# A change to a kernel

A Trainium2 kernel in Tile. Each change is traced through the code before it is run; then its result is given, and at the end why.

## The inputs

From the reference program:

~~~python
D_MODEL = 1024
BATCH = 1
SEQ = 256
DEPTH = 2
N_Q_HEADS = 8
N_KV_HEADS = 2
HEAD_DIM = 128
Q_GROUP = N_Q_HEADS // N_KV_HEADS
ATTN_WIDTH = N_Q_HEADS * HEAD_DIM
KV_WIDTH = N_KV_HEADS * HEAD_DIM
ROPE_AXIS_DIM = HEAD_DIM // 2
ROPE_THETA = 10000.0
GRID_W = 64
Q_BLOCK = 128
LRU_WIDTH = D_MODEL
LRU_BLOCKS = 8
LRU_BLOCK_W = LRU_WIDTH // LRU_BLOCKS
CONV_WIDTH = 4
CONV_PAD_LEFT = 2
CONV_PAD_RIGHT = 1
LRU_C = 8.0
N_BRANCHES = 2
IN_WIDTH = ATTN_WIDTH + 2 * KV_WIDTH + 2 * LRU_WIDTH + N_BRANCHES * D_MODEL
D_FF = 2816
N_EXPERTS = 8
TOP_K = 2
EXPERT_FF = 3584
N_DENSE = (DEPTH + 1) // 2
N_MOE = DEPTH // 2
N_MOD = 6
NORM_EPS = 1e-6
kernel_name = "hybrid_rglru_gqa_axialrope_moe_encoder"
~~~

The reference program's inputs, by name, type and shape:

~~~text
x: float32 [1, 256, 1024]
c: float32 [1, 1024]
w_mod: float32 [2, 1024, 6144]
b_mod: float32 [2, 6144]
w_in: float32 [2, 1024, 5632]
q_norm_gain: float32 [2, 128]
k_norm_gain: float32 [2, 128]
conv_w: float32 [2, 4, 1024]
conv_b: float32 [2, 1024]
lru_w_a: float32 [2, 2, 8, 128, 128]
lru_b_a: float32 [2, 2, 1024]
lru_w_x: float32 [2, 2, 8, 128, 128]
lru_b_x: float32 [2, 2, 1024]
lru_lambda: float32 [2, 2, 1024]
w_o_attn: float32 [2, 1024, 1024]
w_o_lru: float32 [2, 1024, 1024]
w_out: float32 [2, 1024, 1024]
ffn_w_gate: float32 [1, 1024, 2816]
ffn_w_up: float32 [1, 1024, 2816]
ffn_w_down: float32 [1, 2816, 1024]
router_w: float32 [1, 1024, 8]
router_b: float32 [1, 8]
moe_w_gate: float32 [1, 8, 1024, 3584]
moe_w_up: float32 [1, 8, 1024, 3584]
moe_w_down: float32 [1, 8, 3584, 1024]
final_gain: float32 [1024]
~~~

## The kernel

This version passes the check below. Parts that the changes do not touch are left out, as marked.

~~~python
import contextlib
import numpy as np
import concourse.bass as bass
import concourse.tile as tile
from concourse import mybir
from concourse.bass import ds
F32 = mybir.dt.float32
F32R = mybir.dt.float32r
I32 = mybir.dt.int32
U32 = mybir.dt.uint32
AF = mybir.ActivationFunctionType
OP = mybir.AluOpType
AX = mybir.AxisListType
T = 256
D = 1024
ND = D // 128
# ... lines 17 to 19 left out
E_FF = 3584
# ... lines 21 to 27 left out
_ID, _IOTA = 0, 128
NC_ = 256
def trunk(tc, a, out, dbg=None):
# ... lines 31 to 33 left out
    wts = ctx.enter_context(tc.tile_pool(name="wts", bufs=1))
# ... lines 35 to 37 left out
    V, S, PE, G = nc.vector, nc.scalar, nc.tensor, nc.gpsimd
# ... lines 39 to 50 left out
    def buf(tag, shape, dt=F32, name=None):
        return act.tile(list(shape), dt, name=name or tag, tag=tag, bufs=BUFS.get(tag, 1))
    def big(name, dt=F32, shape=(128, ND, T)):
        return buf("big", shape, dt, name)
    def pm(name, shape):
        return psp.tile(shape, F32, name=name, tag="m", bufs=4)
    def pd(name, shape):
        return psp.tile(shape, F32, name=name, tag="d", bufs=4)
    def axpy(m, r, w):
        V.scalar_tensor_tensor(out=m, in0=r, scalar=w, in1=m, op0=OP.mult, op1=OP.add)
    def load(src, tag, q=None, halves=False):
        r = slot(tag)
        for c in ((slice(0, 1024), slice(1024, 2048)) if halves else (slice(0, 2048),)):
            (q or nc.sync).dma_start(out=r[:, c], in_=src[:, c])
        return r
    def split_act(hi, lo, src):
        S.copy(hi, src)
        V.tensor_tensor(out=lo, in0=src, in1=hi.bitcast(F32), op=OP.subtract)
    class Unit:
# ... lines 70 to 73 left out
        def __init__(self, src, mm_hi, mm_lo, post=None):
            self.src, self.mm_hi, self.mm_lo, self.post = src, mm_hi, mm_lo, post
    ON_V, ON_G = [(V, 0, 2048)], [(G, 0, 2048)]
    BOTH = [(V, 0, 1408), (G, 1408, 2048)]
    HALVES = [(V, 0, 704), (G, 704, 1024), (V, 1024, 1728), (G, 1728, 2048)]
    class Run:
        def __init__(self, units, raw, wl, nxt=(), carry=((), {}, {}), engs=None, extra={}):
            self.units, self.tag, self.wl, self.nxt, self.engs, self.extra = units, raw, wl, nxt, engs or (ON_V,), extra
            self.la = len(SLOTS[wl]) - 1
            self.pe_at, self.ev_at, self.on, self.last_at = {}, {}, {}, {}
            self.raw, self.hi, self.lo = list(carry[0]), dict(carry[1]), dict(carry[2])
            self.i = 0
        def total(self):
            return len(self.units) + len(self.nxt)
        def carry(self):
            n = len(self.units)
            return (self.raw[n:],) + tuple({j - n: v for j, v in d.items() if j >= n} for d in (self.hi, self.lo))
        def at(self, u, pe=None, ev=None):
            if pe:
                self.pe_at.setdefault(u, []).append(pe)
            if ev:
                self.ev_at.setdefault(u, []).append(ev)
        def defer(self, pe=None, ev=None, d=1):
            self.at(self.i + d, pe, ev)
        def place(self, j):
            return j - sum(x < j for x in self.extra)
        def ahead(self, i):
            n = len(self.raw)
            while n in self.extra or self.place(n) < self.place(i + self.la + 1) + len(SLOTS[self.tag]):
                n += 1
            return n
        def loads(self, upto):
            while len(self.raw) < min(upto, self.total()):
                j, n = len(self.raw), len(self.units)
                src = self.units[j].src if j < n else self.nxt[j - n]
                if j in self.extra:
                    nc.sync.dma_start(out=self.extra[j], in_=src)
                    self.raw.append(self.extra[j])
                else:
                    self.raw.append(load(src, self.tag, halves=self.halves(j)))
        def halves(self, j):
            return j < len(self.units) and self.units[j].halves
        def make_hi(self, j):
            if j < self.total() and j not in self.hi:
                self.hi[j] = slot("wh")
                for c in ((slice(0, 1024), slice(1024, 2048)) if self.halves(j) else (slice(0, 2048),)):
                    S.copy(self.hi[j][:, c], self.raw[j][:, c])
        def make_lo(self, j):
            if j < self.total() and j not in self.lo:
                self.lo[j] = slot(self.wl)
                for eng, c0, c1 in self.on.get(j, HALVES if self.halves(j) else self.engs[j % len(self.engs)]):
                    eng.tensor_tensor(out=self.lo[j][:, c0:c1], in0=self.raw[j][:, c0:c1],
                                      in1=self.hi[j][:, c0:c1].bitcast(F32), op=OP.subtract)
# ... lines 127 to 132 left out
        def go(self, upto=None):
            upto = len(self.units) if upto is None else upto
            while self.i < upto:
# ... lines 136 to 149 left out
                for f in self.pe_at.pop(i, []):
# ... lines 151 to 154 left out
                for f in self.ev_at.pop(i, []) + self.last_at.pop(i, []):
# ... lines 156 to 161 left out
    xT = act.tile([128, ND, T], F32, name="xT", tag="xT", bufs=1)
# ... lines 163 to 167 left out
    ident = con[:, _ID:_ID + 128]
    iota = con[:, _IOTA:_IOTA + 128]
    crow = act.tile([128, D], F32, name="crow", tag="row", bufs=1)
    modc = [cst.tile([128, 48], F32, name=f"modc{l}") for l in range(2)]
    class Mod:
        def __init__(self, l, i):
            self.l, self.i = l, i
            self.c = modc[l][:, 4 * i:4 * i + 4]
            self.r = [None, None]
        def load1(self, hv, q=None, tag="mod", halves=False):
            self.r[hv] = load(a["w_mod"][self.l, self.i, hv], tag, q, halves)
        def cols(self, j):
            return self.r[j // 2][:, (j % 2) * D:(j % 2 + 1) * D], self.c[:, j:j + 1]
        def sum(self, j):
            r, c = self.cols(j)
            V.scalar_tensor_tensor(out=r, in0=r, scalar=1.0, in1=crow, op0=OP.mult, op1=OP.mult, accum_out=c)
        def mul(self, j):
            r, c = self.cols(j)
            G.tensor_tensor(out=r, in0=r, in1=crow, op=OP.mult)
        def add(self, j):
            r, c = self.cols(j)
# ... lines 189 to 196 left out
    def mod_task(run, u0, m, n, tag="mod"):
        run.at(u0 - 1, ev=lambda: m.load1(0, G, tag))
        if tag != "mod1":
            run.at(u0 - 1, ev=lambda: m.load1(1, G, tag))
# ... lines 201 to 203 left out
        if tag == "mod1":
            run.at(u0 + 2, ev=lambda: m.load1(1, G, tag))
# ... lines 206 to 210 left out
    def rsqrt(y, x, scale, eng=V, tag="rq"):
        n = x.shape[1]
        m = buf(tag + "m", [128, 8])[:, 0:n]
        u = buf(tag + "u", [128, 8])[:, 0:n]
        V.tensor_scalar(m, x, scale, EPS, op0=OP.mult, op1=OP.add)
        yi = y.bitcast(I32)
        V.tensor_scalar(yi, m.bitcast(I32), 1, None, op0=OP.logical_shift_right)
        V.tensor_scalar(yi, yi, -1.0, float(0x5f3759df), op0=OP.mult, op1=OP.add)
        for _ in range(3):
# ... lines 220 to 227 left out
    class Norm:
        def __init__(self, bank=pd, rw=None):
            self.p, self.bank, self.rw, self.begun = None, bank, rw, False
        def square(self, f):
            sq = buf("t1k", [128, T], name="sq")
            S.activation(sq, xT[:, f, :], AF.Square)
            return sq
        def pair(self, f):
            sq = buf("t2k", [128, 2, T], name="sq2")
            S.activation(sq, xT[:, f:f + 2, :], AF.Square)
            return sq
        def mm(self, o, lhsT, rhs, last):
            if self.p is None:
                self.p = self.bank("ssq", [128, 9, 2])
            PE.matmul(o(self.p), lhsT, rhs, start=not self.begun, stop=last, skip_group_check=True)
            self.begun = True
        def sums(self, sq, last=False):
# ... lines 245 to 262 left out
        def scale(self, bank):
            self.root()
            dg = buf("t1k", [128, 2, 128], name="dg")
            V.tensor_tensor(out=dg, in0=ident[:, None, :].to_broadcast([128, 2, 128]),
                            in1=self.rs[:, :, None].to_broadcast([128, 2, 128]), op=OP.mult)
            self.rb = bank("rb", [128, T])
            PE.matmul(self.rb, ones, dg.rearrange("p t n -> p (t n)"), start=True, stop=True)
        def split(self, l, sh, sc):
            self.hh, self.hl = big("hh", F32R), big("hl", F32R)
            self.part(l, sh, sc, range(ND), 9)()
            return self.hh, self.hl
        def part(self, l, sh, sc, fs, late=4, room=None):
            prev = []
            def low():
                f, h = prev.pop(0)
# ... lines 278 to 282 left out
            for f in fs:
                if room is None and f % 2 == 0:
                    two = buf("t2k", [128, 2, T], name="h")
                h = room[:, f, :] if room is not None else two[:, f % 2, :]
# ... lines 287 to 293 left out
    def unit_T(src, x, use, last=False, new=False):
        st = {}
        kw = dict(skip_group_check=True)
        def part(fs, w, parts, first):
            w = w.rearrange("p (k f) -> p k f", k=ND)
            for k in range(ND):
                for f in fs:
                    for v, xv in enumerate(parts):
                        PE.matmul(st["p"][f][:, 0, :], w[:, k, f * 128:(f + 1) * 128], xv[:, k, :],
                                  start=(f == fs[0] and k == 0 and v == 0 and first), stop=(not first and k == ND - 1), **kw)
        def mm_hi(w):
            st["w"] = w
            if last:
                st["p"] = [pm("gt", [128, 1, T]), pm("gt", [128, 1, T])]
            else:
                p = pm("gt", [128, 2, T])
# ... lines 310 to 328 left out
    def units_tok(src, x, use):
        st = {}
        def half(hv):
            def go(w, parts, first, last):
                for kk in range(4):
                    for t in range(2):
                        for v, xv in enumerate(parts):
                            PE.matmul(st["p"][t], xv[:, 4 * hv + kk, t * 128:(t + 1) * 128], w[:, kk * 512:(kk + 1) * 512],
                                      start=(first and kk == 0 and v == 0), stop=(last and kk == 3))
            def mm_hi(w):
                if hv == 0:
                    st["p"] = [pm("gk", [128, 512]) for _ in range(2)]
# ... lines 341 to 346 left out
    def mixer(l, nrm, run, U):
# ... lines 348 to 350 left out
        units = run.units
        def h():
            return M["hh"], M["hl"]
        def tiny():
            lam = vec[:, vb + _LAM:vb + _LAM + 16]
            sp = buf("rt", [128, 6, 16], name="sp")
# ... lines 357 to 375 left out
        def tables():
            cs = buf("t2k", [128, 2, 256], name="cs")
            gn = buf("t1k", [128, 2, 128], name="gn")
# ... lines 379 to 382 left out
            for g in range(2):
                for t in range(2):
                    ts = slice(t * 128, (t + 1) * 128)
# ... lines 386 to 391 left out
        def use_xr(b):
            def use(p):
                if b == 0:
                    M["xc"] = buf("big2", [128, ND, T], name="xc")
                xr = buf("t1k", [128, T], name="xr")
                S.copy(xr, p[:, 1, :])
# ... lines 398 to 407 left out
        def lru(hf, u_load, u_gate, u_root, u_scan):
# ... lines 409 to 412 left out
            def gate_pe(e, j):
                def go():
                    p = K["p", e, j] = pd("gate", [128, 2, T])
                    for g in range(2):
                        PE.matmul(p[:, g, :], K["w"][:, g, e, j, :], M["xc"][:, n0 + j, :], start=True, stop=True)
                return go
            def gate_ev(e, j):
                def go():
                    if j == 0:
                        tri = big("tri", F32, (128, 2, 4, T))
# ... lines 423 to 431 left out
                    if j == 3:
                        xc = M["xc"][:, n0:n0 + 4, :]
                        G.tensor_tensor(out=ti, in0=ti, in1=xc, op=OP.mult)
                        G.tensor_tensor(out=ti, in0=ti, in1=xc, op=OP.add)
# ... lines 436 to 441 left out
            def scan(e):
                def go():
                    tr, ti, la = K[e]
                    if hf == 0 and e == 0:
                        M["hs"] = big("hs")
# ... lines 447 to 454 left out
                    else:
                        V.tensor_tensor_scan(out=tr.rearrange("p n t -> p (n t)")[:, ::-1], data0=af[:, ::-1],
                                             data1=uf[:, ::-1], initial=0.0, op0=OP.mult, op1=OP.add)
                        G.tensor_tensor(out=hs, in0=hs, in1=tr, op=OP.add)
# ... lines 459 to 469 left out
        def rope(p, n, g, t, ss):
            sq = buf("t2k", [128, n, 128], name="qsq")
            o = buf("t2k", [128, n, 128], name="qr")
            u = buf("t2k", [128, n, 128], name="qu")
            ts = slice(t * 128, (t + 1) * 128)
# ... lines 475 to 480 left out
            V.tensor_tensor(out=o, in0=p3, in1=tab[:, g, 0, ts][:, None, :].to_broadcast([128, n, 128]), op=OP.mult)
            for s in range(2):
                V.tensor_tensor(out=u5[:, :, :, s, :], in0=p5[:, :, :, 1 - s, :],
                                in1=s4[:, :, s, :][:, None, :, :].to_broadcast([128, n, 2, 32]), op=OP.mult)
            G.tensor_tensor(out=o, in0=o, in1=u, op=OP.add)
            V.tensor_reduce(out=ss, in_=sq, axis=AX.X, op=OP.add)
            return o
        def use_kv(p):
# ... lines 489 to 493 left out
            for t in range(2):
                os.append(rope(p[t][:, 0:256], 2, 1, t, sm[:, 2 * t:2 * t + 2]))
                S.copy(M["vt"][:, t, :], p[t][:, 256:512])
            rk = buf("rsk", [128, 4])
            rsqrt(rk, sm, 1.0 / 128, G, "rp")
            for t in range(2):
                G.tensor_tensor(out=os[t], in0=os[t], in1=rk[:, 2 * t:2 * t + 2][:, :, None].to_broadcast([128, 2, 128]), op=OP.mult)
            def pe():
                M["kp"] = pd("kTp", [128, 2, T])
                for t in range(2):
                    for g in range(2):
                        PE.transpose(M["kp"][:, g, t * 128:(t + 1) * 128], os[t][:, g, :], ident)
            run.defer(pe, lambda: S.copy(M["kT"], M["kp"]), d=2)
        def use_q(c):
            def use(p):
                if c == 0:
                    M["qT"] = big("qT")
                sq = buf("smq", [128, 2, 4])
                def one(t):
                    o = rope(p[t], 4, 0, t, sq[:, t, :])
                    P = {}
                    def pe():
                        P["p"] = pd("qTp", [128, 4, 128])
                        for j in range(4):
                            PE.transpose(P["p"][:, j, :], o[:, j, :], ident)
                    def ev():
                        S.copy(M["qT"][:, 4 * c:4 * c + 4, t * 128:(t + 1) * 128], P["p"])
                        if t == 1:
                            r = M["rq", c] = buf("rsq", [128, 8])
                            rsqrt(r, sq.rearrange("p t h -> p (t h)"), 1.0 / 128, G, "rp")
                            G.tensor_scalar(r, r, 128.0 ** -0.5, None, op0=OP.mult)
                    run.defer(pe, ev, d=2)
                one(0)
                run.defer(ev=lambda: one(1))
            return use
        def heads(h0, u):
# ... lines 530 to 532 left out
            def scores():
                for n in hs:
                    H["s", n] = pd("score", [128, 2, T])
                    for t in range(2):
                        PE.matmul(H["s", n][:, t, :], M["qT"][:, h0 + n, t * 128:(t + 1) * 128], M["kT"][:, g, :],
                                  start=True, stop=True)
            def softmax():
                sc = buf("sc", [128, 3, 2, 2])
                rq = M["rq", c].rearrange("p (t h) -> p t h", t=2)[:, :, h0 % 4:h0 % 4 + 2]
                for n in hs:
                    V.tensor_reduce(out=sc[:, 0, :, n], in_=H["s", n], axis=AX.X, op=OP.max)
                V.scalar_tensor_tensor(out=sc[:, 1], in0=sc[:, 0], scalar=-1.0, in1=rq, op0=OP.mult, op1=OP.mult)
                for n in hs:
                    pr = H["p", n] = buf("t2k", [128, 2, T], name="pr")
# ... lines 547 to 553 left out
                G.tensor_tensor(out=p, in0=p, in1=sc[:, 2, :, 1:2].to_broadcast([128, 2, T]), op=OP.mult)
            def turn_pe():
                for n in hs:
                    H["t", n] = pm("prT", [128, 2, T])
                    for t in range(2):
                        for k in range(2):
                            PE.transpose(H["t", n][:, k, t * 128:(t + 1) * 128],
                                         H["p", n][:, t, k * 128:(k + 1) * 128], ident)
            def turn_ev():
                for n in hs:
                    H["pT", n] = buf("t2k", [128, 2, T], name="pT")
                    S.copy(H["pT", n], H["t", n])
            def values_pe():
                H["y"] = pd("yat", [128, 2, T])
                for n in hs:
                    for k in range(2):
                        PE.matmul(H["y"][:, n, :], M["vt"][:, k, g * 128:(g + 1) * 128], H["pT", n][:, k, :],
                                  start=(k == 0), stop=(k == 1))
            def values_ev():
                if h0 == 0:
                    M["ah"], M["al"] = big("ah", F32R), buf("big2", [128, ND, T], F32R, "al")
# ... lines 575 to 578 left out
        def use_gate(n, b):
            def use(p):
                if b == 0:
                    M[n] = big(n)
                S.activation(M[n][:, 2 * b:2 * b + 2, :], p, AF.Tanh, scale=0.5)
            return use
        def use_xg(b):
            def use(p):
                if b == 0:
                    M["yh"], M["yl"] = big("yh", F32R), big("yl", F32R)
                fs = slice(2 * b, 2 * b + 2)
                ge = buf("t2k", [128, 2, T], name="ge")
# ... lines 591 to 599 left out
        def use_oattn(b):
            def use(p):
                if b == 0:
                    M["mh"], M["ml"] = big("mh", F32R), big("ml", F32R)
                fs = slice(2 * b, 2 * b + 2)
# ... lines 605 to 609 left out
        n2 = Norm(rw=(lambda: R["rw"]) if l else None)
        def use_out(b):
            sq = [None, None]
            def one(p, j):
                f = 2 * b + j
                V.scalar_tensor_tensor(out=xT[:, f, :], in0=p, scalar=modcol(l, 2, f),
                                       in1=xT[:, f, :], op0=OP.mult, op1=OP.add)
# ... lines 617 to 623 left out
            def use(p):
                one(p[:, 0, :], 0)
                one(p[:, 1, :], 1)
# ... lines 627 to 629 left out
                else:
                    G.tensor_tensor(out=M["sq"], in0=M["sq"], in1=s2, op=OP.add)
                if b == 2:
                    G.tensor_tensor(out=M["sq"][:, 0, :], in0=M["sq"][:, 0, :], in1=M["sq"][:, 1, :], op=OP.add)
                run.defer(pe, d=0)
            def use_last(p, j):
                one(p[:, 0, :], j)
# ... lines 637 to 652 left out
        def pre():
            if l:
                nrm.scale(pd)
                nrm.split(1, 0, 1)
            M["hh"], M["hl"] = nrm.hh, nrm.hl
        units[U].pre = pre
# ... lines 659 to 677 left out
    def ffn(nrm, run, U):
        M = {}
        NB = D_FF // 256
        units = run.units
        n1 = Norm(pm)
# ... lines 683 to 688 left out
        def use_up(b):
            def use(p):
                sg = buf("t2k", [128, 2, T], name="sg")
                Ah, Al = (buf("t2k", [128, 2, T], F32R, "A" + v) for v in "hl")
# ... lines 693 to 695 left out
                M["A", b] = Ah, Al
            return use
        def unit_down(b):
            st = {}
            last = b == NB - 1
            def go(v, w, i, dt):
                PE.matmul(M["dac"][dt // 2][:, dt % 2, :], w[:, i * D + dt * 128:i * D + (dt + 1) * 128],
                          M["A", b][v][:, i, :], start=(v == 0 and not st.get("lo") and b == 0 and i == 0 and dt % 2 == 0),
                          stop=(last and i == 1 and bool(st.get("lo"))), skip_group_check=True)
            def mm_hi(w):
                if b == 0:
                    M["dac"] = [pd("dacc", [128, 2, T]) for _ in range(4)]
# ... lines 708 to 752 left out
        def pre():
            nrm.scale(pd)
            M["hh"], M["hl"] = nrm.split(0, 3, 4)
        units[U].pre = pre
# ... lines 757 to 759 left out
    NF = E_FF // 512
    PAIR = 12 * NF
    BLOCKS = NE // 2 * PAIR
    def steps_of(names):
        return [(t[0], t[1], int(t[2:]), b) for t in names for b in range(2 if t[1] == "i" else 1)]
    TOGETHER = ["Ai0", "Bi0"]
    for s_ in range(1, NF):
        TOGETHER += [f"Ai{s_}", f"Ad{s_ - 1}", f"Bi{s_}", f"Bd{s_ - 1}"]
    TOGETHER[-1:] = [f"Ad{NF - 1}", f"Bd{NF - 2}", f"Bd{NF - 1}"]
    TOGETHER = steps_of(TOGETHER)
    ALONE = ["Ai0"]
    for s_ in range(1, NF):
# ... lines 772 to 777 stand in the diff
    def in_order(g):
        X, *u = TOGETHER[g % PAIR // 2]
        return block(2 * (g // PAIR) + (X == "B"), *u, g % 2)
    def ring(g):
        return R["ring"][g % R["size"]]
    def fetch_moe(upto):
        while R["n"] < min(upto, BLOCKS):
            nc.sync.dma_start(out=ring(R["n"]), in_=in_order(R["n"]))
            R["n"] += 1
    def router_dve():
        rw = vec[:, _VR:_VR + 64].rearrange("p (k e) -> p k e", k=ND)
        t = buf("t1k", [128, 8, 8], name="rwt")
        c = buf("rwc", [128, 8])
        V.tensor_tensor(out=t.rearrange("p e k -> p k e"), in0=rw,
                        in1=modc[1][:, 24:32][:, :, None].to_broadcast([128, 8, 8]), op=OP.mult)
        V.tensor_reduce(out=c, in_=t, axis=AX.X, op=OP.add)
        V.tensor_tensor(out=rw, in0=rw, in1=modc[1][:, 32:40][:, :, None].to_broadcast([128, 8, 8]), op=OP.mult)
        R["rw"] = rw
        R["c"] = c
    def router_pe():
        R["p"] = pd("rbias", [128, 8])
        PE.matmul(R["p"], ones, R["c"], start=True, stop=True)
    def router_ev():
        R["b"] = buf("rb", [128, 8])
        V.tensor_tensor(out=R["b"], in0=R["p"], in1=rbrow, op=OP.add)
    def begin0():
        tri = buf("t1k", [128, 128], name="tri")
        nc.sync.dma_start(out=tri, in_=a["tri"])
# ... lines 806 to 811 stand in the diff
    def begin():
        R["ring"] += raws[:3] + [place3(F32)]
        fetch_moe(7)
    def begin2():
        R["acc"] = big("acc", F32, (128, 2, D))
        R["rows"] = {(t, 0): to_rows(t, 0) for t in range(2)}
        for t in range(2):
            V.tensor_copy(R["acc"][:, t, 0:512], R["rows"][t, 0])
    def to_rows(t, q):
        p = pm("rows", [128, 4, 128])
        for j in range(4):
            PE.transpose(p[:, j, :], xT[:, 4 * q + j, t * 128:(t + 1) * 128], ident)
        return p.rearrange("p a b -> p (a b)")
    def moe(nrm):
        tri, all1 = R["tri"][:, 0:128], R["tri"][:, 128:256]
        acc, th = R["acc"], big("th", F32, (128, 2, D))
        for t in range(2):
            R["rows"][t, 1] = to_rows(t, 1)
        for n in ("wh0", "wh1", "wh2", "wl0", "wl1"):
            R["ring"].append(wts.tile([128, 2048], F32, name=n + "r", tag=n, bufs=1))
        R["ring"] += [big("ring", F32, (128, 2048)) for _ in range(2)]
        R["ring"].append(buf("big2", [128, 2048], F32, "ring2"))
        assert len(R["ring"]) == R["size"]
        fetch_moe(R["size"])
        nrm.root()
        for q in range(2):
            for t in range(2):
                S.activation(th[:, t, q * 512:(q + 1) * 512], R["rows"][t, q], AF.Identity, scale=nrm.rs[:, t:t + 1])
        for t in range(2):
            S.copy(acc[:, t, 512:], R["rows"][t, 1])
        lg = buf("lg", [128, 2, 8])
        rt = buf("rt", [128, 2, 8, 8])
        mx, sel, cw, pos, m1, pos2 = (rt[:, :, j, :] for j in range(6))
# ... lines 845 to 847 left out
        def f1(t):
            V.scalar_tensor_tensor(out=lg[:, t, :], in0=nrm.p[:, 0:8, t], scalar=nrm.rs[:, t:t + 1], in1=R["b"],
# ... lines 850 to 856 left out
        def f5(t):
            V.tensor_scalar(sel[:, t, :], iota[:, 0:8], fx[:, t, 0:1], None, op0=OP.is_equal)
            V.tensor_scalar(m1[:, t, :], iota[:, 0:8], fx[:, t, 1:2], None, op0=OP.is_equal)
        tmr = R["tri"][:, 256:272].rearrange("p (t e) -> p t e", t=2)
# ... lines 861 to 865 left out
        pp = pd("posp", [128, 3, 8])
        PE.matmul(pp[:, 0, :], tri, tmr[:, 0, :], start=True, stop=True)
        PE.matmul(pp[:, 1, :], all1, tmr[:, 0, :], start=True, stop=False)
        PE.matmul(pp[:, 1, :], tri, tmr[:, 1, :], start=False, stop=True)
        PE.matmul(pp[:, 2, :], all1, tmr[:, 0, :], start=True, stop=False)
        PE.matmul(pp[:, 2, :], all1, tmr[:, 1, :], start=False, stop=True)
        V.tensor_tensor(out=pw[:, :, 1:2], in0=mx[:, :, 1:2], in1=mx[:, :, 0:1], op=OP.subtract)
        S.activation(pw[:, :, 1:2], pw[:, :, 1:2], AF.Exp)
        S.activation(buf("sqt", [128, 1]), eps, AF.Silu)
        ci = buf("ci", [128, 8], I32)
        V.scalar_tensor_tensor(out=pos, in0=pp[:, 0:2, :], scalar=1.0, in1=tmr.bitcast(F32), op0=OP.add, op1=OP.mult)
        V.tensor_scalar(pos, pos, -1.0, None, op0=OP.add)
# ... lines 878 to 884 stand in the diff
                V.tensor_scalar(oh[:, t, :], iota, (pos2 if second else pos)[:, t, e:e + 1], None, op0=OP.is_equal)
            return oh
        def gather(oh, x, q):
            p = pm("gat", [128, 4, 128])
            for j in range(4):
                k = 4 * q + j
                for t in range(2):
                    PE.matmul(p[:, j, :], th[:, t, k * 128:(k + 1) * 128], oh[:, t, :], start=(t == 0), stop=(t == 1))
            def ev():
                for j in range(4):
# ... lines 895 to 903 left out
        class Flow:
            def __init__(self):
                self.units, self.pe_at, self.ev_at, self.i = [], {}, {}, 0
            def at(self, u, pe=None, ev=None):
                if pe:
                    self.pe_at.setdefault(u, []).append(pe)
                if ev:
                    self.ev_at.setdefault(u, []).append(ev)
            def defer(self, pe=None, ev=None, d=1):
                self.at(self.i + d, pe, ev)
            def gather(self, u, e, x, second=False):
                st = {}
                self.at(u, ev=lambda: st.update(o=pick(e, second)))
                for q in range(2):
                    self.at(u + 1 + q, lambda q=q: st.update({q: gather(st["o"], x, q)}), lambda q=q: st[q]())
            def go(self, raw):
                for i, u in enumerate(self.units):
                    self.i = i
                    u(raw(i))
                    for f in self.pe_at.pop(i, []) + self.ev_at.pop(i, []):
# ... lines 924 to 966 stand in the diff
                else:
                    self.flow.defer(pe, ev)
# ... lines 969 to 989 stand in the diff
                        for t in range(2):
                            PE.transpose(p[:, t, :], ow[:, t].rearrange("p r s -> p (r s)"), ident)
                        S.copy(Sw[:, place + g], p)
# ... lines 993 to 1008 stand in the diff
                    cc = slice(c * 512, (c + 1) * 512)
                    V.tensor_tensor(out=acc[:, t, cc], in0=acc[:, t, cc], in1=p[c], op=OP.add)
                    if self.e == NE - 1:
                        finish(t, c)
            def end(self):
                self.rows()
                p = [self.scatter(t, pm) for t in range(2)]
                for t in range(2):
                    self.add(t, p[t])
        fs = buf("fs", [128, 2, 2])
        fgrow = th[:, 0, :]
        def finish(t, c):
            cc = slice(c * 512, (c + 1) * 512)
            S.activation(buf("t2k", [128, 512], name="fsq"), acc[:, t, cc], AF.Square, accum_out=fs[:, t, c:c + 1])
            if c == 0:
                G.tensor_tensor(out=acc[:, t, cc], in0=acc[:, t, cc], in1=fgrow[:, cc], op=OP.mult)
        def gate_row(flow):
            dg = {}
            def diag(q):
                dg[q] = [buf("t1k", [128, 2, 128], name="dg") for _ in range(2)]
                for j in range(4):
                    V.tensor_scalar(dg[q][j // 2][:, j % 2, :], ident, modcol(1, 5, 4 * q + j), None, op0=OP.mult)
            def pe(q):
                if q == 0:
                    dg["p"] = pm("g2", [128, 4, 128])
                for j in range(4):
                    PE.matmul(dg["p"][64 * q:64 * q + 64, j, :], ones[:, 0:64], dg[q][j // 2][:, j % 2, :],
                              start=True, stop=True)
            for q in range(2):
# ... lines 1038 to 1051 stand in the diff
            if p + 1 < NE // 2:
                f.gather(12, 2 * p + 2, x_of(2 * p + 2))
                f.gather(18, 2 * p + 3, x_of(2 * p + 3))
            else:
                f.at(4, ev=lambda: nc.sync.dma_start(out=fgrow, in_=a["final_gain"][None, :].partition_broadcast(128)))
# ... lines 1057 to 1063 stand in the diff
                f.at(last + 1 + t, lambda t=t: st.update({t: A.scatter(t, pm)}), lambda t=t: A.add(t, st[t]))
            base, size = PAIR * p, R["size"]
            def raw(i):
                fetch_moe(base + 2 * i + size)
                return [ring(base + 2 * i + h) for h in range(2)]
            f.go(raw)
            fetch_moe(base + PAIR + size)
# ... lines 1071 to 1077 stand in the diff
                for q in range(2):
                    gather(o, xbig[:, e % 2], q)()
            f.at(ALONE.index(("A", "d", NF - 3, 0)), X.backs(0))
            st = {"n": 0}
            def raw(i):
                while st["n"] < min(2 * i + R["size"], 2 * len(ALONE)):
                    nc.sync.dma_start(out=ring(base + st["n"]), in_=block(e, *ALONE[st["n"] // 2][1:], st["n"] % 2))
                    st["n"] += 1
                return [ring(base + 2 * i + h) for h in range(2)]
            f.go(raw)
            X.end()
        def general(p, groups):
# ... lines 1090 to 1096 stand in the diff
            if p + 1 < NE // 2:
                for e in (2 * p + 2, 2 * p + 3):
                    o = pick(e)
                    for q in range(2):
                        gather(o, x_of(e), q)()
            else:
                nc.sync.dma_start(out=fgrow, in_=a["final_gain"][None, :].partition_broadcast(128))
# ... lines 1104 to 1133 stand in the diff
        V.tensor_scalar(pw[:, :, 0:1], pw[:, :, 1:2], 1.0, None, op0=OP.add)
        V.reciprocal(pw[:, :, 0:1], pw[:, :, 0:1])
        V.tensor_tensor(out=pw[:, :, 1:2], in0=pw[:, :, 1:2], in1=pw[:, :, 0:1], op=OP.mult)
        for t in range(2):
            V.tensor_scalar(cw[:, t, :], sel[:, t, :], pw[:, t, 0:1], None, op0=OP.mult)
            V.scalar_tensor_tensor(out=cw[:, t, :], in0=m1[:, t, :], scalar=pw[:, t, 1:2], in1=cw[:, t, :],
                                   op0=OP.mult, op1=OP.add)
        for p in range(NE // 2):
            n0 = R["n"]
# ... lines 1143 to 1159 stand in the diff
        fr.root(ss)
        for t in range(2):
            to = out[0, t * 128:(t + 1) * 128, :]
            S.activation(acc[:, t, 0:512], acc[:, t, 0:512], AF.Identity, scale=fr.rs[:, t:t + 1])
            nc.sync.dma_start(out=to[:, 0:512], in_=acc[:, t, 0:512])
            V.scalar_tensor_tensor(out=acc[:, t, 512:], in0=acc[:, t, 512:], scalar=fr.rs[:, t:t + 1], in1=fgrow[:, 512:],
                                   op0=OP.mult, op1=OP.mult)
            nc.sync.dma_start(out=to[:, 512:], in_=acc[:, t, 512:])
    nc.sync.dma_start(out=crow, in_=a["c"].partition_broadcast(128))
    start = [Mod(0, i) for i in range(4)]
# ... lines 1170 to 1174 left out
    n1 = Norm(pm)
# ... lines 1176 to 1179 left out
    for n, (u, k, tag) in enumerate(MODS):
        mod_task(run, u, Mod(0, 4 + n), k, tag)
    for n, (l, i) in enumerate([(0, 10), (0, 11), (1, 0), (1, 1), (1, 2), (1, 3), (1, 4), (1, 5)]):
        mod_task(run, MIX + 1 + 4 * n - (n == 7), Mod(l, i), 3)
    for n, (u, k, tag) in enumerate(MODS):
        mod_task(run, MIX + FFN + u, Mod(1, 6 + n), k, tag)
    n1.hh, n1.hl = big("hh", F32R), big("hl", F32R)
    c0, c1, c2, c3 = (start[i] for i in (0, 2, 1, 3))
# ... lines 1188 to 1195 left out
    for j in range(4):
        c0.sum(j)
# ... lines 1198 to 1200 left out
    run.units[0].halves = True
    run.loads(1)
    c0.done()
    c1.done()
    sq = big("sq")
    S.activation(sq, xT, AF.Square)
    G.tensor_tensor(out=sq[:, 0:4, :], in0=sq[:, 0:4, :], in1=sq[:, 4:8, :], op=OP.add)
# ... lines 1208 to 1213 left out
    n1.scale(pm)
# ... lines 1215 to 1223 left out
    run.on[0] = [(G, 0, 1024), (G, 1024, 2048)]
# ... lines 1225 to 1245 left out
def _by_cols(w):
    b = w.shape[:-2]
    w = w.reshape(b + (ND, 128, w.shape[-1] // 256, 256))
    return np.ascontiguousarray(np.moveaxis(w, -2, -4).swapaxes(-3, -2)).reshape(b + (-1, 128, 2048))
def _by_depth(w):
    b = w.shape[:-2]
    w = w.reshape(b + (2, 4, 128, w.shape[-1] // 512, 512))
    return np.ascontiguousarray(np.moveaxis(w, -2, -5).swapaxes(-3, -2)).reshape(b + (-1, 2, 128, 2048))
def _by_depth_n(w):
    b = w.shape[:-2]
    w = w.reshape(b + (-1, 4, 128, 2, 512))
    return np.ascontiguousarray(np.moveaxis(w, -2, -4).swapaxes(-3, -2)).reshape(b + (-1, 2, 128, 2048))
def _by_rows(w):
    b = w.shape[:-2]
    w = w.reshape(b + (w.shape[-2] // 256, 2, 128, D))
# ... lines 1261 to 1264 left out
def _layout(inputs):
# ... lines 1266 to 1285 left out
    arrays["vecs"] = np.concatenate(parts, axis=1)
# ... lines 1287 to 1292 left out
    pos = np.arange(T)
    inv = np.exp(np.float32(-np.log(10000.0)) * (np.float32(2.0) * np.arange(32, dtype=np.float32) / np.float32(64))).astype(np.float32)
    ang = np.stack([(pos // GRID_W).astype(np.float32)[:, None] * inv, (pos % GRID_W).astype(np.float32)[:, None] * inv], 1)
# ... lines 1296 to 1301 left out
def kernel(**inputs):
# ... lines 1303 to 1306 left out
    aps = {n: nc.dram_tensor(f"in_{n}_dram", v.shape, mybir.dt.from_np(v.dtype), kind="ExternalInput").ap()
# ... lines 1308 to 1313 left out
~~~

## The check

Each version is built for the chip and then run in the instruction-level simulator with its race detector on. The run must end, and the outputs must be finite and agree with the reference within bounds. A version can fail by a data race, a semaphore race, a deadlock, NaN or inf, wrong values, a read of memory that it has not written, or a refusal by the build. The simulator fills memory that was never written with NaN and refuses most reads of bytes that still belong to an earlier tile. Tile gives a tile its slot at its first write; tiles of one tag take their slots in the order in which the code first writes them, while other ready work may be reordered; a deadlock over slots is found when the kernel is built.

## Change 1, to the kernel above

~~~diff
--- before.py
+++ after.py
@@ -772,6 +772,8 @@
         ALONE += [f"Ai{s_}", f"Ad{s_ - 1}"]
     ALONE = steps_of(ALONE + [f"Ad{NF - 1}"])
     assert 2 * len(TOGETHER) == PAIR and 4 * len(ALONE) == PAIR
+    WAYS = [(2, 2), (3, 2), (4, 2), (5, 1), (6, 2)]
+    NW = len(WAYS)
     R = {"ring": [], "n": 0}
     def block(e, kind, s, b, i):
         return a[("moe_w_gate", "moe_w_up")[i]][e, 2 * s + b] if kind == "i" else a["moe_w_down"][e, s, i]
@@ -806,6 +808,12 @@
         R["tri"] = buf("t2k", [128, 272], F32R, name="trir")
         G.tensor_copy(R["tri"][:, 0:128], tri)
         G.tensor_copy(R["tri"][:, 128:256], ones)
+        wy = R["ways"] = buf("wy", [128, 3, NW + 1])
+        for i, (qa, qb) in enumerate(WAYS):
+            for j, v in enumerate((32.0 * qa, 32.0 * qb, float(i))):
+                G.memset(wy[:, j, i:i + 1], v)
+        for j, v in enumerate((512.0, 512.0, float(NW))):
+            G.memset(wy[:, j, NW:], v)
         R["ring"] += raws[4:]
         R["size"] = 15
         fetch_moe(3)
@@ -878,7 +886,8 @@
         xs = [big("xs", F32, (128, 2, ND, 128)) for _ in range(2)]
         xbig = act.tile([128, 2, ND, 128], F32, name="xbig", tag="xT", bufs=1)
         Sw = big("Sw", F32, (128, 4, 2, 128))
-        g2h = act.tile([128, 512], F32, name="g2h", tag="row", bufs=1)
+        g2 = act.tile([128, 768], F32, name="g2h", tag="row", bufs=1)
+        g2h, g2q = g2[:, 0:512], g2[:, 512:768]
         def pick(e, second=False):
             oh = buf("t1k", [128, 2, 128], name="oh")
             for t in range(2):
@@ -924,43 +933,55 @@
                         f()
                 assert not self.pe_at and not self.ev_at
         class Expert:
-            def __init__(self, e, n, flow):
-                self.e, self.n, self.flow = e, n, flow
+            def __init__(self, e, q, flow):
+                self.e, self.flow = e, flow
+                self.size = [64] * (q // 2) + [32] * (q % 2)
+                self.n = len(self.size)
                 self.E, self.A, self.Y = {}, {}, None
             def x(self, g, k):
                 x = x_of(self.e) if g < 2 else xbig[:, self.e % 2]
-                return x[:, k, g % 2 * 64:g % 2 * 64 + 64]
+                return x[:, k, g % 2 * 64:g % 2 * 64 + self.size[g]]
+            def cols(self, g):
+                return 8 * self.size[g]
+            def places(self, g):
+                z, n = self.size[g], self.cols(g)
+                return [(slice(z * i, z * i + z), i * n // 512, slice(i * n % 512, i * n % 512 + n)) for i in range(128 // z)]
             def unit(self, kind, s, b):
                 return (lambda raw: self.unit_in(s, b, raw)) if kind == "i" else lambda raw: self.unit_down(s, b, raw)
             def unit_in(self, s, b, raw):
                 w = [r.rearrange("p (k f) -> p k f", k=4) for r in raw]
                 if b == 0:
-                    self.E[s] = [pm("egu", [128, 512]) for _ in range(self.n)]
+                    self.E[s] = [pm("egu", [128, self.cols(g)]) for g in range(self.n)]
                 for kk in range(4):
                     k = 4 * b + kk
                     for g in range(self.n):
-                        for m in range(2):
-                            PE.matmul(self.E[s][g][64 * m:64 * m + 64, :], self.x(g, k), w[m][:, kk, :],
+                        for h, m, cc in self.places(g):
+                            PE.matmul(self.E[s][g][h, :], self.x(g, k), w[m][:, kk, cc],
                                       start=(k == 0), stop=(k == ND - 1))
                 if b == 1:
                     self.flow.defer(ev=lambda: self.silu(s), d=0)
             def silu(self, s):
                 As, pt = [], []
-                for E in self.E.pop(s):
-                    A = buf("t2k", [64, 512], name="A")
+                for g, E in enumerate(self.E.pop(s)):
+                    A = buf("t2k", [64, self.cols(g)], name="A")
                     S.activation(A, E[0:64, :], AF.Silu)
                     V.tensor_tensor(out=A, in0=A, in1=E[64:128, :], op=OP.mult)
                     As.append(A)
                 at = self.A[s] = buf("t4k", [128, self.n, 4, 64], name="AT")
                 def pe():
                     for A in As:
-                        p = pm("aT", [128, 4, 64])
-                        for j in range(4):
+                        nj = A.shape[1] // 128
+                        p = pm("aT", [128, nj, 64])
+                        for j in range(nj):
                             PE.transpose(p[:, j, :], A[:, j * 128:(j + 1) * 128], ident[0:64, 0:64])
                         pt.append(p)
                 def ev():
                     for g, p in enumerate(pt):
-                        S.copy(at[:, g], p)
+                        if self.size[g] == 64:
+                            S.copy(at[:, g], p)
+                        else:
+                            S.copy(at[:, g, :, 0:32].rearrange("p (h j) s -> p j h s", h=2),
+                                   p.rearrange("p j (h s) -> p j h s", h=2))
                 if self.n > 3:
                     pe()
                     ev()
@@ -969,21 +990,22 @@
             def unit_down(self, s, b, raw):
                 w = [r.rearrange("p (j n) -> p j n", j=4) for r in raw]
                 if s == 0:
-                    self.Y = [pd("Y", [128, 512]) for _ in range(self.n)]
+                    self.Y = [pd("Y", [128, self.cols(g)]) for g in range(self.n)]
                 for j in range(4):
                     for g in range(self.n):
-                        for c in range(2):
-                            PE.matmul(self.Y[g][64 * c:64 * c + 64, :], self.A[s][:, g, j, :], w[c][:, j, :],
+                        for h, c, cc in self.places(g):
+                            PE.matmul(self.Y[g][h, :], self.A[s][:, g, j, 0:self.size[g]], w[c][:, j, cc],
                                       start=(s == 0 and j == 0), stop=(s == NF - 1 and j == 3))
             def backs(self, place):
                 self.place = place
                 pt = []
                 def pe():
                     for g in range(self.n):
-                        ow = buf("t1k", [128, 2, 2, 64], name="ow")
+                        z = self.size[g]
+                        ow = buf("t1k", [128, 2, 128 // z, z], name="ow")
                         c0, e = g % 2 * 64, self.e
                         for t in range(2):
-                            V.tensor_scalar(ow[:, t], iota[:, c0:c0 + 64][:, None, :].to_broadcast([128, 2, 64]),
+                            V.tensor_scalar(ow[:, t], iota[:, c0:c0 + z][:, None, :].to_broadcast([128, 128 // z, z]),
                                             (pos2 if g > 1 else pos)[:, t, e:e + 1], cw[:, t, e:e + 1],
                                             op0=OP.is_equal, op1=OP.mult)
                         p = pm("owT", [128, 2, 128])
@@ -993,16 +1015,16 @@
                 return pe
             def rows(self):
                 self.ys = []
-                for Y in self.Y:
-                    ys = buf("t2k", [128, 512], name="ys")
-                    V.tensor_tensor(out=ys, in0=Y, in1=g2h, op=OP.mult)
+                for g, Y in enumerate(self.Y):
+                    ys = buf("t2k", [128, self.cols(g)], name="ys")
+                    V.tensor_tensor(out=ys, in0=Y, in1=g2h if self.size[g] == 64 else g2q, op=OP.mult)
                     self.ys.append(ys)
             def scatter(self, t, bank):
                 p = [bank("sct", [128, 512]) for _ in range(2)]
                 for g, ys in enumerate(self.ys):
-                    for c in range(2):
-                        h = slice(64 * c, 64 * c + 64)
-                        PE.matmul(p[c], Sw[h, self.place + g, t, :], ys[h, :], start=(g == 0), stop=(g == self.n - 1))
+                    for h, c, cc in self.places(g):
+                        PE.matmul(p[c][:, cc], Sw[h, self.place + g, t, :], ys[h, :], start=(g == 0),
+                                  stop=(g == self.n - 1 and (g == 0 or cc.stop == 512)))
                 return p
             def add(self, t, p):
                 for c in range(2):
@@ -1038,14 +1060,17 @@
                 flow.at(4 + 3 * q, ev=lambda q=q: diag(q))
                 flow.at(5 + 3 * q, lambda q=q: pe(q))
             flow.at(8, ev=lambda: S.copy(g2h, dg["p"].rearrange("p a b -> p (a b)")))
-        def together(p, n):
+            for q in range(4):
+                flow.at(9, ev=lambda q=q: G.dma_start(out=g2q[32 * q:32 * q + 32, :],
+                                                      in_=g2h[64 * (q // 2):64 * (q // 2) + 32, q % 2 * 256:q % 2 * 256 + 256]))
+        def together(p, qa, qb):
             f = Flow()
-            X = {"A": Expert(2 * p, n, f), "B": Expert(2 * p + 1, 1, f)}
+            X = {"A": Expert(2 * p, qa, f), "B": Expert(2 * p + 1, qb, f)}
             f.units = [X[x].unit(kind, s, b) for x, kind, s, b in TOGETHER]
             if p == 0:
                 f.gather(0, 1, x_of(1))
                 gate_row(f)
-            if n > 2:
+            if qa > 4:
                 o = pick(2 * p, True)
                 for q in range(2):
                     gather(o, xbig[:, 0], q)()
@@ -1057,7 +1082,7 @@
                 f.at(PAIR // 2 - 2, ev=lambda: S.activation(buf("sqt", [128, 1]), eps, AF.Sqrt))
             last = max(i for i, u in enumerate(TOGETHER) if u[0] == "A")
             f.at(TOGETHER.index(("A", "d", NF - 3, 0)), X["A"].backs(0))
-            f.at(TOGETHER.index(("B", "d", NF - 3, 0)), X["B"].backs(n))
+            f.at(TOGETHER.index(("B", "d", NF - 3, 0)), X["B"].backs(X["A"].n))
             A, st = X["A"], {}
             f.at(last, ev=A.rows)
             for t in range(2):
@@ -1071,7 +1096,7 @@
             X["B"].end()
         def alone(e, n, base):
             f = Flow()
-            X = Expert(e, n, f)
+            X = Expert(e, 2 * n, f)
             f.units = [X.unit(kind, s, b) for _, kind, s, b in ALONE]
             if n > 2:
                 o = pick(e, True)
@@ -1090,7 +1115,7 @@
             base = PAIR * p
             if p == 0:
                 f = Flow()
-                f.units = [lambda raw: None] * 9
+                f.units = [lambda raw: None] * 10
                 f.gather(0, 1, x_of(1))
                 gate_row(f)
                 f.go(lambda i: None)
@@ -1104,30 +1129,33 @@
                 S.activation(buf("sqt", [128, 1]), eps, AF.Sqrt)
             for i in range(2):
                 e = 2 * p + i
-                with tc.If(groups[i] > (13 if i == 0 else 1)) as many:
+                with tc.If(groups[i] > (NW + 1 if i == 0 else 1)) as many:
                     alone(e, 4, base + 42 * i)
                 with many.Else():
-                    with tc.If(groups[i] > (12 if i == 0 else 0)) as two:
+                    with tc.If(groups[i] > (NW if i == 0 else 0)) as two:
                         alone(e, 2, base + 42 * i)
                     with two.Else():
                         alone(e, 1, base + 42 * i)
             R["n"] = base + PAIR
             fetch_moe(base + PAIR + R["size"])
-        gr = rt[:, 0, 6:8, 0:4]
         pc = pp[:, 2, :].rearrange("p (e two) -> p two e", two=2)
+        gr = rt[:, 0, 6, :].rearrange("p (two e) -> p two e", two=2)
+        wn = buf("wn", [128, 2, 4, NW + 1])
         for i in range(2):
-            V.tensor_scalar(gr[:, i, :], pc[:, i, :], 64.0, None, op0=OP.is_gt)
-            for c in (128.0, 192.0):
-                V.scalar_tensor_tensor(out=gr[:, i, :], in0=pc[:, i, :], scalar=c, in1=gr[:, i, :], op0=OP.is_gt, op1=OP.add)
-        way = rt[:, 1, 6, 0:4]
-        V.scalar_tensor_tensor(out=way, in0=gr[:, 1, :], scalar=3.0, in1=gr[:, 0, :], op0=OP.mult, op1=OP.add)
-        V.tensor_scalar(way, way, 3.0, 4.0, op0=OP.min, op1=OP.mult)
+            V.tensor_tensor(out=wn[:, i], in0=pc[:, i, :][:, :, None].to_broadcast([128, 4, NW + 1]),
+                            in1=R["ways"][:, i, :][:, None, :].to_broadcast([128, 4, NW + 1]), op=OP.is_gt)
+        V.tensor_tensor(out=wn[:, 0], in0=wn[:, 0], in1=wn[:, 1], op=OP.max)
+        V.scalar_tensor_tensor(out=wn[:, 0], in0=wn[:, 0], scalar=100.0,
+                               in1=R["ways"][:, 2, :][:, None, :].to_broadcast([128, 4, NW + 1]), op0=OP.mult, op1=OP.add)
+        V.tensor_scalar(gr, pc, 64.0, None, op0=OP.is_gt)
+        V.scalar_tensor_tensor(out=gr, in0=pc, scalar=128.0, in1=gr, op0=OP.is_gt, op1=OP.add)
+        V.tensor_tensor(out=wn[:, 0, :, NW], in0=wn[:, 0, :, NW], in1=gr[:, 0, :], op=OP.add)
         cv = ci.rearrange("p (e two) -> p two e", two=2)
-        V.tensor_tensor(out=cv[:, 0, :], in0=way, in1=gr[:, 0, :], op=OP.add)
+        V.tensor_reduce(out=cv[:, 0, :], in_=wn[:, 0], axis=AX.X, op=OP.min)
         V.tensor_copy(cv[:, 1, :], gr[:, 1, :])
         oh0 = pick(0)
         evs = [gather(oh0, x_of(0), q) for q in range(2)]
-        cnt = nc.values_load_multi_w_load_instructions(ci[0:1, :], min_val=0, max_val=16)[1]
+        cnt = nc.values_load_multi_w_load_instructions(ci[0:1, :], min_val=0, max_val=NW + 2)[1]
         for f in evs:
             f()
         V.tensor_scalar(pos2, pos, -128.0, None, op0=OP.add)
@@ -1143,17 +1171,19 @@
             def branch(f, *args):
                 R["n"] = n0
                 f(p, *args)
-            way_p = cnt[2 * p]
-            with tc.If(way_p > 3) as more:
-                with tc.If(way_p > 7) as yet:
-                    with tc.If(way_p > 11) as other:
+            def choose(w0, w1):
+                if w1 - w0 == 1:
+                    if w0 == NW:
                         branch(general, cnt[2 * p:2 * p + 2])
-                    with other.Else():
-                        branch(together, 3)
-                with yet.Else():
-                    branch(together, 2)
-            with more.Else():
-                branch(together, 1)
+                    else:
+                        branch(together, *WAYS[w0])
+                    return
+                mid = (w0 + w1) // 2
+                with tc.If(cnt[2 * p] > mid - 1) as more:
+                    choose(mid, w1)
+                with more.Else():
+                    choose(w0, mid)
+            choose(0, NW + 1)
         fr = Norm()
         ss = buf("rs", [128, 2])
         V.tensor_tensor(out=ss, in0=fs[:, :, 0], in1=fs[:, :, 1], op=OP.add)
~~~

### Trace

1. Hunks in order.
- `WAYS`, `NW = 5`: constants.
- `begin0`: new SBUF tile `wy` [128,3,6], filled by GpSimd memsets.
- `g2` [128,768], tag "row", split into `g2h` (0:512) and `g2q` (512:768).
- `Expert.__init__`, `x`, `cols`, `places`: groups of 64 or 32 slots.
- `unit_in`: `E` tiles (tag "m") of `cols(g)` columns, matmuls per place.
- `silu`: `A` [64, cols], `aT` [128,nj,64], rearranged copy into `at`.
- `unit_down`: `Y` tiles (tag "d") and matmuls per place.
- `backs`: `ow` [128,2,128//z,z].
- `rows`: `g2q` for 32-groups.
- `scatter`: matmuls into `p[c][:, cc]` per place, new `stop`.
- `gate_row`: four GpSimd DMAs `g2h` to `g2q` at step 9.
- `together(p, qa, qb)`, `backs(X["A"].n)`, `alone` with `2 * n`.
- `general`: 10 dummy units, thresholds `NW + 1`, `NW`.
- Way selection through new tile `wn` [128,2,4,6]; `max_val=7`.
- `choose`: binary tree of `tc.If`.

2. Sizes per way. (2,2): A [64], B [64]. (3,2): A [64,32], B [64]. (4,2): A [64,64]. (5,1): A [64,64,32], B [32]. (6,2): A [64,64,64], B [64]. `Sw` has 4 places; the largest use is 3+1 = 4, as in the old `together(3)`. `d` tiles for `Y` reach 4, equal to `bufs=4`. Both fit.

3. `places` by hand. z=64, n=512: (0:64, 0, 0:512), (64:128, 1, 0:512), which is the old loop. z=32, n=256: (0:32, 0, 0:256), (32:64, 0, 256:512), (64:96, 1, 0:256), (96:128, 1, 256:512).

4. `unit_in` for a 32-group: four matmuls with output partitions 0, 32, 64, 96 of one bank, each `start=(k == 0)`. Does one start clear the bits of another group? The Trainium skill, PSUM — Partial Sum Buffer, states that the first matmul clears the bank only on the quadrants it writes. Each place has its own quadrant, so the four groups are independent. All contract over 128 rows, so they are column tiles, not row tiles. `unit_down` has the same shape and closes the same way.

5. `silu` for a 32-group. `E[0:64]` holds gate: partitions 0:32 with ff 0:256, 32:64 with ff 256:512; `E[64:128]` holds up likewise. `A` is [64,256], nj=2. `p[q, j, h*32+s]` is slot s at ff `h*256 + j*128 + q`, block `2h+j`. `at[..., 0:32].rearrange("p (h j) s -> p j h s", h=2)` puts it in block `h*2+j`. The two agree. Columns 32:64 of that group stay unwritten, and `unit_down` reads `0:self.size[g]` only, so nothing unwritten is read.

6. `g2q`. `g2h` partitions 0:64 hold output columns 0:512, partitions 64:128 hold 512:1024. `Y` quadrant i holds columns 256i:256i+256. DMA q=0 takes `g2h[0:32, 0:256]`, q=1 `[0:32, 256:512]`, q=2 `[64:96, 0:256]`, q=3 `[64:96, 256:512]`: columns 0, 256, 512, 768 onwards. The copy at step 8 writes `g2h` before the step 9 reads, and `general` now runs 10 units, so index 9 is popped and the assert holds. `g2` at 768 columns is smaller than `crow` at 1024 under the same tag.

7. Way selection. `wy` columns 0:5 and 5:6 are all memset for j=0..2. `wn[:,0]` = 100·(misfit) + index; column 5 has limits 512, never exceeded with 256 tokens, and gets 5 + `gr[:,0]` in 5..7. The minimum lies in 0..7, inside `max_val`. `choose(0,6)`: mid 3; (3,6) mid 4; (4,6) mid 5 gives `general` for values above 4. Every way is reached by its index. All six leaves are traced, so ways (3,2) and (5,1) are built whatever the data.

8. `scatter`, 64-group alone. Place 0 uses rows 0:64 into `p[0]`, place 1 rows 64:128 into `p[1]`. Different row tiles write different banks, as before.

9. `scatter`, 32-group. `PE.matmul(p[c][:, cc], Sw[h, ...], ys[h, :])` contracts over 32 partitions. The output has 128 partitions. Place 0: rows 0:32 into `p[0][:, 0:256]`. Place 1: rows 32:64 into `p[0][:, 256:512]`. Place 2: rows 64:96 into `p[1][:, 0:256]`. Place 3: rows 96:128 into `p[1][:, 256:512]`. `p[0]` is one [128,512] tile, 2 KiB per partition, one bank. Do places 0 and 1 collide? They are neighbours on TensorE, row tiles 0 and 32, writing the same bank on all four quadrants. The same skill page states that two TensorE writes from different row tiles into one bank and quadrant raise the collision error, and that software has to synchronise them. The Trainium skill, TensorE: Matmul & The Clock Gate, states that such row-tiled matmuls start about 4 ns apart and run together, so program order does not separate them. Tile gives two TensorE instructions queue order only. No printed line puts a wait between them. Places 2 and 3 repeat this in `p[1]`. In way (3,2) the preceding g=0 matmul on rows 0:64 into `p[0]` is followed closely by rows 32:64 under another tile size. This is a PSUM bank conflict.

10. Accumulation flags in the same loop. Way (3,2): g=0 starts the whole bank with `stop` false; g=1 place 0 has `cc.stop` 256, no stop; place 1 stops. The sums are right if ordered. Way (5,1), expert B: n=1, g=0, each place has start and stop; the second start clears bits only, data in 0:256 stays, nothing accumulates later. The `stop` expression is shaped to satisfy group bookkeeping, which makes a refusal over groups unlikely.

11. Is the conflict executed? 256 tokens with top 2 over 8 experts give 512 assignments, a mean of 64 per expert. An even expert with 65 to 96 tokens beside an odd one with at most 64 selects (3,2). With four pairs this is likely for at least one, but the counts are data and cannot be fixed here; an odd expert above 64 sends the pair to `general`, which uses only 64-groups. A builder check of the row-tile rule would meet the code on any data; whether one exists is not printed, so the verdict does not rest on it.

12. Operands at partition 96. The skill lists 0/32/64/96 as tile positions, with row taken from where both operands start; `Sw[h]` and `ys[h]` share `h`. These are legal by that statement. `backs` for g=2 uses `pos2` with c0=0, slots 128:160 in way (5,1), matching the gather into `xbig` under `qa > 4`.

13. Weighing. Layouts, unwritten bytes, slot counts and branch values close in steps 2 to 8, 10 and 12. The one open fault is step 9: back-to-back matmuls from different row tiles into one PSUM bank with nothing ordering them, met whenever way (3,2) or (5,1) runs. A refusal at build for the same pattern ranks second, a pass through routing that avoids both ways third. The forecast is a data race on the `sct` bank.

Verdict before the run: it fails with a data race (chance of passing: 30 in 100).

### Result

The version failed with a data race.

~~~text
PsumBankConflict: PSUM bank conflict (core 0): PE WRITE(sct_25552) and the earlier PE WRITE(sct_25552) both use PSUM bank 2, partitions 0-31, and nothing orders them: the earlier instruction is PE instruction #6116 and engine PE is only synchronized with PE instructions through #6101. PSUM collision: two Tensor Engine matmuls from different row tiles (stationary operands at SBUF partitions 0 and 32, tiling mode 32x128) write the same PSUM bank quadrant (partitions 0-127 and 0-127) without ordering. The PE array runs different row tiles of one tiling mode concurrently; on trn2 this is NRT error 1004 (PSUM_COLLISION) at 4 or more fp32 columns per matmul and silently wrong sums at 1-2 columns.
Prior Instruction I-25556 :  PE Matmult wait:S[DVE_49]>=901 out=[dt.float32@sct_25552_set:[[512, 128], [1, 256]]] in=[dt.float32@ys_25539_set:[[256, 32], [1, 256]], dt.float32@Sw_6949_set+256:[[1024, 32], [1, 128]]] start_tensor_calc=False stop_tensor_calc=False tile_size=(32, 128) tile_position=(0, 0)  update:S[PE_49]++1
Current Instruction I-25557 :  PE Matmult out=[dt.float32@sct_25552_set+256:[[512, 128], [1, 256]]] in=[dt.float32@ys_25539_set+8192:[[256, 32], [1, 256]], dt.float32@Sw_6949_set+33024:[[1024, 32], [1, 128]]] start_tensor_calc=False stop_tensor_calc=True tile_size=(32, 128) tile_position=(32, 0)  update:S[PE_49]++1
~~~

## Trying a fix

Step 9 of the trace found this fault. Instructions I-25556 and I-25557 are places 0 and 1 of a 32-group in `scatter`: `ys` rows at partitions 0 and 32, columns 0:256 and 256:512 of one `sct` bank. Each bank needs one row tile per group.

~~~diff
--- before.py
+++ after.py
@@ -887,6 +887,6 @@
         xbig = act.tile([128, 2, ND, 128], F32, name="xbig", tag="xT", bufs=1)
         Sw = big("Sw", F32, (128, 4, 2, 128))
-        g2 = act.tile([128, 768], F32, name="g2h", tag="row", bufs=1)
-        g2h, g2q = g2[:, 0:512], g2[:, 512:768]
+        g2 = act.tile([128, 1024], F32, name="g2h", tag="row", bufs=1)
+        g2h, g2q = g2[:, 0:512], g2[:, 512:1024]
         def pick(e, second=False):
             oh = buf("t1k", [128, 2, 128], name="oh")
@@ -1017,13 +1017,18 @@
                 self.ys = []
                 for g, Y in enumerate(self.Y):
-                    ys = buf("t2k", [128, self.cols(g)], name="ys")
-                    V.tensor_tensor(out=ys, in0=Y, in1=g2h if self.size[g] == 64 else g2q, op=OP.mult)
+                    ys = buf("t2k", [128, 512], name="ys")
+                    if self.size[g] == 64:
+                        V.tensor_tensor(out=ys, in0=Y, in1=g2h, op=OP.mult)
+                    else:
+                        V.tensor_tensor(out=ys.rearrange("p (r f) -> p r f", r=2),
+                                        in0=Y[:, 0:256][:, None, :].to_broadcast([128, 2, 256]),
+                                        in1=g2q.rearrange("p (r f) -> p r f", r=2), op=OP.mult)
                     self.ys.append(ys)
             def scatter(self, t, bank):
                 p = [bank("sct", [128, 512]) for _ in range(2)]
                 for g, ys in enumerate(self.ys):
-                    for h, c, cc in self.places(g):
-                        PE.matmul(p[c][:, cc], Sw[h, self.place + g, t, :], ys[h, :], start=(g == 0),
-                                  stop=(g == self.n - 1 and (g == 0 or cc.stop == 512)))
+                    for c in range(2):
+                        h = slice(64 * c, 64 * c + 64)
+                        PE.matmul(p[c], Sw[h, self.place + g, t, :], ys[h, :], start=(g == 0), stop=(g == self.n - 1))
                 return p
             def add(self, t, p):
@@ -1061,6 +1066,7 @@
                 flow.at(5 + 3 * q, lambda q=q: pe(q))
             flow.at(8, ev=lambda: S.copy(g2h, dg["p"].rearrange("p a b -> p (a b)")))
+            flow.at(9, ev=lambda: G.memset(g2q, 0.0))
             for q in range(4):
-                flow.at(9, ev=lambda q=q: G.dma_start(out=g2q[32 * q:32 * q + 32, :],
+                flow.at(9, ev=lambda q=q: G.dma_start(out=g2q[32 * q:32 * q + 32, q % 2 * 256:q % 2 * 256 + 256],
                                                       in_=g2h[64 * (q // 2):64 * (q // 2) + 32, q % 2 * 256:q % 2 * 256 + 256]))
         def together(p, qa, qb):
~~~

`g2q` holds each quadrant's gain in its own half and zeros elsewhere, so `ys` is block diagonal. `Sw` repeats the 32 slots in each quadrant, so a 64-row contraction gives the same sums. Rows 0:64 write only `p[0]`, rows 64:128 only `p[1]`. `g2` grows to 1024 columns, equal to `crow`; `ys` fits `t2k`. The remaining risks are the broadcast of `Y` and a fault hidden later in the run; both look small. Chance of passing: 84 in 100.

The patched version passed the check.

The run confirms the cure: in `scatter`, rows 0:64 write `p[0]` and rows 64:128 write `p[1]`, for groups of either size. The patched version was not run on a chip. The 32-slot groups stay, but give up the narrow `ys`: half of each such tile is zeros, and `g2q` needs a memset. The check compared outputs, yet does not show that way (5,1) executed. No other printed place has the slip.

## Why change 1 failed

The Trainium skill, PSUM — Partial Sum Buffer, gives the rule: different row tiles may not write one bank and quadrant at the same time, and software has to order them. At 256 columns a chip would raise error 1004 too. Before the change, `h = slice(64 * c, 64 * c + 64)` in `scatter` gave each bank one row tile.

The trace in hindsight. Step 9 decided it, and it holds.

Step 11 left open whether the pattern executes; the run settles it. The `Sw` offset 256 in a row of 1024 elements is place 1 with t=0, and a 32-slot group there is expert A's g=1 in way (3,2). The build accepted the kernel, which removes the refusal ranked second in step 13 and shows step 12's partition-96 operands to be buildable.

The same conflict in `p[1]` is not reported, because the run stopped at the `p[0]` pair, and the message does not show whether way (5,1) would have run. The patched version has the pattern in neither bank.

To carry over. When a change splits a contraction into row tiles of fewer than 128 partitions, list each matmul's operand start partition against its PSUM bank. Two row tiles of one tiling mode writing one bank quadrant can collide even at disjoint columns, unless a wait, an explicit drain or separate PSUM tiles part them.
